# Start-up loads, gain transposes and the output-projection pipeline reordered across engines

A Trainium2 kernel in raw Bass, reviewed for correctness before it was run.

## The reference

~~~python
import math
import jax, jax.numpy as jnp
from jax import lax
import numpy as np
D_MODEL = 1024
BATCH = 1
SEQ = 1024
DEPTH = 1
CHUNK = 64
D_MIX = D_MODEL
D_A = D_MIX // 2
H_A = 4
C_A = D_A // H_A
MIX_BLOCK = 128
D_B = D_MIX - D_A
HEAD_DIM = 64
H_B = D_B // HEAD_DIM
KV_B = 2
GQA = H_B // KV_B
WINDOW = 128
WIN_CHUNKS = WINDOW // CHUNK
N_BUCKETS = 32
MAX_DISTANCE = 128
IN_WIDTH = 2 * D_A + D_B + 2 * KV_B * HEAD_DIM
D_FF = -(-8 * D_MODEL // (3 * 256)) * 256
EPS = 1e-6
NEG = -1e30
kernel_name = "hybrid_sgu_swa_sink_t5_trunk"
def rms_norm(x, g):
    xf = x.astype(jnp.float32)
    y = xf * lax.rsqrt(jnp.mean(xf * xf, axis=-1, keepdims=True) + EPS)
    return (y * g.astype(jnp.float32)).astype(x.dtype)
def layer_norm(x, g, b):
    xf = x.astype(jnp.float32)
    mu = jnp.mean(xf, axis=-1, keepdims=True)
    var = jnp.mean(jnp.square(xf - mu), axis=-1, keepdims=True)
    y = (xf - mu) * lax.rsqrt(var + EPS)
    return (y * g.astype(jnp.float32) + b.astype(jnp.float32)).astype(x.dtype)
def t5_bucket(rel):
    nb = N_BUCKETS // 2
    bucket = (rel > 0).astype(jnp.int32) * nb
    n = jnp.abs(rel)
    max_exact = nb // 2
    large = max_exact + (jnp.log(jnp.maximum(n, 1).astype(jnp.float32) / max_exact)
                         / math.log(MAX_DISTANCE / max_exact) * (nb - max_exact)).astype(jnp.int32)
    large = jnp.minimum(large, nb - 1)
    return bucket + jnp.where(n < max_exact, n, large)
def spatial_gating(u, v, ln_g, ln_b, w_s, b_s):
    B, S, _ = v.shape
    u = jax.nn.gelu(u)
    v = layer_norm(jax.nn.gelu(v), ln_g, ln_b)
    vb = v.reshape(B, S // MIX_BLOCK, MIX_BLOCK, H_A, C_A)
    chunk_id = jnp.arange(MIX_BLOCK) // CHUNK
    mask = chunk_id[:, None] >= chunk_id[None, :]
    w = jnp.where(mask[None], w_s, jnp.zeros_like(w_s))
    mixed = jnp.einsum('hpq,bnqhc->bnphc', w, vb) + b_s.T[None, None, :, :, None]
    return u * mixed.reshape(B, S, D_A)
def window_sink_attention(q, k, v, sinks, rel_bias):
    B, S = q.shape[:2]
    NC = S // CHUNK
    W = WIN_CHUNKS * CHUNK
    qc = q.reshape(B, NC, CHUNK, KV_B, GQA, HEAD_DIM)
    def band(t):
        tc = t.reshape(B, NC, CHUNK, KV_B, HEAD_DIM)
        tp = jnp.pad(tc, ((0, 0), (WIN_CHUNKS - 1, 0), (0, 0), (0, 0), (0, 0)))
        return jnp.concatenate([tp[:, s:s + NC] for s in range(WIN_CHUNKS)], axis=2)
    kb, vb = band(k), band(v)
    logits = jnp.einsum('bnqkgd,bnjkd->bnkgqj', qc, kb,
                        preferred_element_type=jnp.float32) * (HEAD_DIM ** -0.5)
    qpos = jnp.arange(CHUNK)[:, None]
    jpos = jnp.arange(W)[None, :]
    rel = jpos - (WIN_CHUNKS - 1) * CHUNK - qpos
    bias = rel_bias[t5_bucket(rel)].astype(jnp.float32)
    bias = bias.transpose(2, 0, 1).reshape(KV_B, GQA, CHUNK, W)
    key_abs = jnp.arange(NC)[:, None] * CHUNK + jpos - (WIN_CHUNKS - 1) * CHUNK
    valid = key_abs >= 0
    logits = jnp.where(valid[None, :, None, None, None, :], logits + bias, NEG)
    sink = sinks.astype(jnp.float32).reshape(1, 1, KV_B, GQA, 1, 1)
    m = jnp.maximum(jnp.max(logits, axis=-1, keepdims=True), sink)
    p = jnp.exp(logits - m)
    denom = jnp.sum(p, axis=-1, keepdims=True) + jnp.exp(sink - m)
    out = jnp.einsum('bnkgqj,bnjkd->bnqkgd', (p / denom).astype(v.dtype), vb)
    return out.reshape(B, S, H_B * HEAD_DIM)
def setup_inputs(seed: int = 0) -> dict:
    key = jax.random.key(seed)
    ks = jax.random.split(key, 18)
    f32 = jnp.float32
    nrm = lambda k, shape, s: jax.random.normal(k, shape, f32) * s
    return {
        "x": nrm(ks[0], (BATCH, SEQ, D_MODEL), 1.0),
        "mix_norm_g": 1.0 + nrm(ks[1], (DEPTH, D_MODEL), 0.05),
        "w_in": nrm(ks[2], (DEPTH, D_MODEL, IN_WIDTH), D_MODEL ** -0.5),
        "sgu_ln_g": 1.0 + nrm(ks[3], (DEPTH, D_A), 0.05),
        "sgu_ln_b": nrm(ks[4], (DEPTH, D_A), 0.02),
        "sgu_w": nrm(ks[5], (DEPTH, H_A, MIX_BLOCK, MIX_BLOCK), MIX_BLOCK ** -0.5),
        "sgu_b": 1.0 + nrm(ks[6], (DEPTH, H_A, MIX_BLOCK), 0.1),
        "sinks": nrm(ks[7], (DEPTH, H_B), 0.5),
        "rel_bias": nrm(ks[8], (N_BUCKETS, H_B), 0.5),
        "group_norm_g": 1.0 + nrm(ks[9], (DEPTH, D_MIX), 0.05),
        "w_out": nrm(ks[10], (DEPTH, D_MIX, D_MODEL), D_MIX ** -0.5),
        "ffn_norm_g": 1.0 + nrm(ks[11], (DEPTH, D_MODEL), 0.05),
        "w_gate": nrm(ks[12], (DEPTH, D_MODEL, D_FF), D_MODEL ** -0.5),
        "w_up": nrm(ks[13], (DEPTH, D_MODEL, D_FF), D_MODEL ** -0.5),
        "w_down": nrm(ks[14], (DEPTH, D_FF, D_MODEL), D_FF ** -0.5),
        "final_norm_g": 1.0 + nrm(ks[15], (D_MODEL,), 0.05),
    }
def reference(x, mix_norm_g, w_in, sgu_ln_g, sgu_ln_b, sgu_w, sgu_b, sinks, rel_bias,
              group_norm_g, w_out, ffn_norm_g, w_gate, w_up, w_down, final_norm_g):
    B, S, _ = x.shape
    splits = [D_A, 2 * D_A, 2 * D_A + D_B, 2 * D_A + D_B + KV_B * HEAD_DIM]
    for l in range(DEPTH):
        h = rms_norm(x, mix_norm_g[l])
        proj = h @ w_in[l]
        u_a, v_a, q, k, v = jnp.split(proj, splits, axis=-1)
        y_a = spatial_gating(u_a, v_a, sgu_ln_g[l], sgu_ln_b[l], sgu_w[l], sgu_b[l])
        y_b = window_sink_attention(q.reshape(B, S, H_B, HEAD_DIM),
                                    k.reshape(B, S, KV_B, HEAD_DIM),
                                    v.reshape(B, S, KV_B, HEAD_DIM),
                                    sinks[l], rel_bias)
        y_a = rms_norm(y_a, group_norm_g[l, :D_A])
        y_b = rms_norm(y_b, group_norm_g[l, D_A:])
        x = x + jnp.concatenate([y_a, y_b], axis=-1) @ w_out[l]
        h = rms_norm(x, ffn_norm_g[l])
        x = x + (jax.nn.silu(h @ w_gate[l]) * (h @ w_up[l])) @ w_down[l]
    return rms_norm(x, final_norm_g)
_drawn_inputs = setup_inputs
def setup_inputs(seed=0):
    import zlib
    import numpy as np
    out = dict(_drawn_inputs(seed))
    spreads = {}
    factors = {'sgu_ln_g': 11.454, 'sgu_ln_b': 27.865, 'sinks': 46.696, 'sgu_b': 3.105}
    for name, (base, spread) in spreads.items():
        noise = np.random.default_rng([zlib.crc32(name.encode()), seed]).standard_normal(out[name].shape)
        drawn = base * np.exp(spread * noise) if base else spread * noise
        out[name] = __import__('jax').numpy.asarray(drawn.astype(out[name].dtype))
    for name, factor in factors.items():
        out[name] = (out[name] * factor).astype(out[name].dtype)
    return out
~~~

## The kernel before

This version passed the check below.

Parts that the change does not touch are left out, as marked.

~~~python
import concourse.bass as bass
from concourse import mybir
from contextlib import ExitStack
def bucket_runs(chunk, window, n_buckets, max_distance):
    nb = n_buckets // 2
    exact = nb // 2
    assert max_distance == exact * 2 ** ((nb - exact) // 2)
    def bucket(rel):
        n = abs(rel)
        far = n if n < exact else min(exact + (n * n // (exact * exact)).bit_length() - 1, nb - 1)
        return (nb if rel > 0 else 0) + far
    runs = []
    for at, rel in enumerate(range(1 - window, chunk)):
        if runs and runs[-1][0] == bucket(rel):
            runs[-1][2] = at + 1
        else:
            runs.append([bucket(rel), at, at + 1])
    return runs
def hybrid_trunk_layer(nc, x, mix_norm_g, w_in, sgu_ln_g, sgu_ln_b, sgu_w, sgu_b, sinks, rel_bias,
                       group_norm_g, w_out, ffn_norm_g, w_gate, w_up, w_down, final_norm_g, out):
    F32, F32R = mybir.dt.float32, mybir.dt.float32r
    ALU, ACT, AX = mybir.AluOpType, mybir.ActivationFunctionType, mybir.AxisListType
    P = 128
    ROWS, D = x.shape
    T = ROWS // P
    K = D // P
    DA = sgu_ln_g.shape[0]
    HA, CA = sgu_w.shape[0], DA // sgu_w.shape[0]
    NBUCK, HB = rel_bias.shape
    DH = (D - DA) // HB
    KV = 2
    G = HB // KV
    CH = 64
    WIN = 2 * CH
    KW = CH + P
    NKV = 2 * KV * DH
    FT = w_gate.shape[1] // P
    IT = FT // 2
    HALF = ROWS // 2
    EPS, NEG = 1e-6, -1e30
    SCALE = DH ** -0.5
    C = 512
    BASE = -(-(nc.sbuf_usable_end - nc.sbuf_bytes_remaining) // 64) * 64
    def at(name, offset, shape, dtype=F32):
        return nc.alloc_sbuf_tensor_at(name, shape, dtype, offset=BASE + offset)
    HALFW = K * C * 4
    KVW = K * NKV * 4
    WQ, WKV = 0, 2 * HALFW
    WU = WKV + 2 * KVW
    WV = WU + 2 * HALFW
    Y0 = WV + 2 * HALFW
    ST = Y0 + T * D * 4
    TILE = K * P * 4
# ... lines 54 to 63 left out
    Y = at("Y", Y0, [P, T, D])
# ... lines 65 to 69 left out
    SM = ST + 5 * TILE + P * 4
# ... lines 71 to 89 left out
    pTB = nxt("pTB", [CH, HB, P])
    ln_g, ln_b = nxt("ln_g", [P, DA]), nxt("ln_b", [P, DA])
    sgu_wT = nxt("sgu_wT", [P, HA, P])
    assert BASE + o[0] <= nc.sbuf_usable_end
    sgu_raw = at("sgu_raw", P1, [P, HA, P])
    rel_rep = at("rel_rep", P1 + DA * 4, [CH, NBUCK, HB])
    vecs = at("vecs", P1 + 2 * DA * 4, [3 * K + HA, P])
    h2_lo = at("h2_lo", P1, [P, K, ROWS], F32R)
    gu_at = [P1 + K * ROWS * 4, WKV + 2 * TILE, WQ, WQ + 2 * TILE]
    gu_hi = [at(f"gu_hi{n}", a, [P, K, P], F32R) for n, a in enumerate(gu_at)]
    gu_lo = [at(f"gu_lo{n}", a + TILE, [P, K, P], F32R) for n, a in enumerate(gu_at)]
    dn_hi = [at(f"dn_hi{n}", WQ + (4 + 2 * n) * TILE, [P, D], F32R) for n in range(2)]
    dn_lo = [at(f"dn_lo{n}", WQ + (5 + 2 * n) * TILE, [P, D], F32R) for n in range(2)]
    a_hi = [at(f"a_hi{n}", WU + 2 * n * TILE, [P, ROWS], F32R) for n in range(2)]
    a_lo = [at(f"a_lo{n}", WU + (2 * n + 1) * TILE, [P, ROWS], F32R) for n in range(2)]
    junk = at("junk", WU + 4 * TILE, [P, D])
    fin_g = at("fin_g", WU + 5 * TILE, [P, D])
    sg = at("sg", WKV, [P, C])
    act = at("act", WKV + C * 4, [P, C])
    assert BASE + gu_at[0] + 2 * TILE <= nc.sbuf_usable_end and WKV + 4 * TILE <= WU
    gains = small[:, 0:3 * K + HA]
    mix_g, grp_g, ffn_g, b_s = (small[:, a:b] for a, b in
                                ((0, K), (K, 2 * K), (2 * K, 3 * K), (3 * K, 3 * K + HA)))
    c0 = [32]
    def cols(n):
        c0[0] += n
        assert c0[0] <= 256
        return small[:, c0[0] - n:c0[0]]
    neg_sink, smax, neg_m, sink_d, den, sink_e, rden = (cols(HB) for _ in range(7))
    st_x, mv_x, ms_x, rstd_x = cols(12), cols(2), cols(2), cols(1)
    st_v, mv_v, ms_v, rstd_v = cols(6), cols(2), cols(1), cols(1)
    st_y, mv_y, ms_y, rstd_y = cols(12), cols(4), cols(4), cols(2 * T)
    st_2, mv_2, ms_2, rstd_2 = cols(12), cols(2), cols(2), cols(1)
    ssq, ms_f, rstd_f, minus_half = cols(T), cols(1), cols(T), cols(1)
    bias_dram = nc.dram_tensor("bias_by_offset", [CH, HB, KW], F32, kind="Internal")
    xt = x.rearrange("(t p) d -> t p d", p=P)
    ot = out.rearrange("(t p) d -> t p d", p=P)
    w_in_k = w_in.rearrange("(k p) n -> p k n", p=P)
    w_out_k = w_out.rearrange("(k p) n -> p k n", p=P)
    w_gate_k = w_gate.rearrange("(k p) n -> p k n", p=P)
    w_up_k = w_up.rearrange("(k p) n -> p k n", p=P)
    w_down_f = w_down.rearrange("(f p) n -> f p n", p=P)
    PIECES = [(c, k, n) for c, n in (("q", 2), ("kv", 4), ("u", 2), ("v", 2)) for k in range(0, K, n)]
    AFTER = {c: 1 + max(i for i, p in enumerate(PIECES) if p[0] == c) for c in w_col}
    NP = len(PIECES)
    NWO = K
    with ExitStack() as ctx:
        ps = ctx.enter_context(nc.psum_tensor("ps", [P, 8, C], F32))
        def sem(name):
            return ctx.enter_context(nc.semaphore(name))
        vecs_in, sgu_in, rel_in, sinks_in, ln_in = (sem(n) for n in ("vecs_in", "sgu_in", "rel_in", "sinks_in", "ln_in"))
        bias_out, bias_in, fin_in = sem("bias_out"), sem("bias_in"), sem("fin_in")
        ident_set, ident_ready, half_ready, zero_ready = (sem(n) for n in ("ident_set", "ident_ready", "half_ready", "zero_ready"))
        rel_built, neg_set, setup_T, gains_ready, wT_ready, sinks_ready, wT_copied = (
            sem(n) for n in ("rel_built", "neg_set", "setup_T", "gains_ready", "wT_ready", "sinks_ready", "wT_copied"))
        win_in = [sem(f"win_in{n}") for n in range(T)]
        win_hi, win_split = sem("win_hi"), sem("win_split")
# ... lines 147 to 164 left out
            sem(n) for n in ("gu_done", "silu_ready", "act_ready", "a_hi_ready", "a_ready", "down_done", "acc_ready"))
        ssq_ready, fin_mse, fin_rstd, fin_ready, stored = (sem(n) for n in ("ssq_ready", "fin_mse", "fin_rstd", "fin_ready", "stored"))
        block = ctx.enter_context(nc.Block())
        @block.sync
        def _(sp):
            sp.dma_start(xs[:], xt[0]).then_inc(x_in, 16)
            for n, (c, k, nk) in enumerate(PIECES):
                if n >= T:
                    sp.wait_ge(win_split, n - T + 1)
                width = w_hi[c].shape[2]
                sp.dma_start(Y[:, n % T, :].rearrange("p (k n) -> p k n", k=nk),
                             w_in_k[:, k:k + nk, w_col[c]:w_col[c] + width]).then_inc(win_in[n % T], 16)
            with sp.Fori(1, T) as r:
                sp.wait_ge(hT_T, 2 * r)
                sp.wait_ge(x_stats, r)
                sp.dma_start(xs[:], xt[bass.ds(r, 1)].rearrange("a p d -> (a p) d")).then_inc(x_in, 16)
            sp.wait_ge(hT_T, 2 * T)
            sp.wait_ge(x_stats, T)
            sp.dma_start(xs[:], xt[0]).then_inc(x_in, 16)
            def ring_load(n, src, nk=1):
                dst = ring[:, n % 2, :].rearrange("p (k n) -> p k n", k=nk) if nk > 1 else ring[:, n % 2, :]
                sp.dma_start(dst, src).then_inc(ring_in[n % 2], 16)
            for n in range(NWO):
                if n >= 2:
                    sp.wait_ge(ring_split, n - 1)
                h, k = n // (K // 2), 2 * (n % (K // 2))
                ring_load(n, w_out_k[:, k:k + 2, h * C:(h + 1) * C], 2)
            def ffn_piece(i, s):
                sp.wait_ge(ring_split, 6 * i + NWO + s - 1)
                if s < 4:
                    src = (w_gate_k, w_up_k)[s % 2][:, :, bass.ds((2 * i + s // 2) * P, P)]
# ... lines 196 to 200 left out
            with sp.Fori(1, T) as r:
                sp.wait_ge(x2_ready, 2 * r)
                sp.dma_start(xs[:], xt[bass.ds(r, 1)].rearrange("a p d -> (a p) d")).then_inc(x_in, 16)
            for s in range(2, 6):
                ffn_piece(0, s)
            sp.wait_ge(o_done, 2 * T)
            sp.dma_start(fin_g[:], final_norm_g.partition_broadcast(P)).then_inc(fin_in, 16)
            with sp.Fori(1, IT) as i:
                for s in range(6):
                    ffn_piece(i, s)
            for r in range(T):
                sp.wait_ge(fin_ready, r + 1)
                sp.dma_start(ot[r], Y[:, r, :]).then_inc(stored, 16)
            sp.wait_ge(stored, 16 * T)
        @block.gpsimd
        def _(pool):
            nc.gpsimd.memset(ident[:], 0.0).then_inc(ident_set, 1)
            nc.gpsimd.memset(minus_half, -0.5).then_inc(half_ready, 1)
            pool.wait_ge(ident_set, 1)
            nc.gpsimd.affine_select(out=ident[:], in_=ident[:], compare_op=ALU.not_equal, fill=1.0, base=0,
                                    pattern=[[-1, P]], channel_multiplier=1).then_inc(ident_ready, 1)
            nc.gpsimd.memset(kT[:, 0:CH], 0.0).then_inc(zero_ready, 1)
            nc.gpsimd.memset(vB[:], 0.0).then_inc(zero_ready, 1)
            def wait_apart(sem, value):
                value = value if isinstance(value, int) else pool.lower_val(value)
                pool.wait_ge(half_ready, 1)
                pool.wait_ge(sem, value)
            def rms_rstd(mv, ms, t_ready, e_ready, out_ap, out_sem, n, groups=1):
                for g in range(groups):
# ... lines 230 to 299 left out
        def _(pe):
            mm = nc.tensor.matmul
            def split_mm(dst, lhs, rhs, start, stop):
                mm(dst, lhs[0], rhs[0], start=start, stop=False)
                mm(dst, lhs[0], rhs[1], start=False, stop=False)
                return mm(dst, lhs[1], rhs[0], start=False, stop=stop)
            pe.wait_ge(ident_ready, 1)
            def rows_T(src):
                for half in range(2):
                    for k in range(4):
# ... lines 310 to 312 left out
            def project(c, r, bank, first, ks=range(K)):
                width = w_hi[c].shape[2]
                for k in ks:
# ... lines 316 to 319 left out
                    if c == "q" and k in (0, K // 2):
                        pe.wait_ge(hT_ready, 2 * r + (1 if k == 0 else 2))
                    last = split_mm(ps[:, bank, 0:width], (hT_hi[:, k], hT_lo[:, k]),
                                    (w_hi[c][:, k], w_lo[c][:, k]), k == 0, k == K - 1)
# ... lines 324 to 347 left out
            def qk_transposed(r):
                for t in range(G):
                    nc.tensor.transpose(ps[:, 4, t * P:(t + 1) * P], q_sb[:, t].rearrange("p g d -> p (g d)"), ident[:])
                pe.wait_ge(kv_ready, r + 1)
                nc.tensor.transpose(ps[:, 2, 0:P], kv_sb[:, 0:KV * DH], ident[:]).then_inc(qk_T, 1)
            def logits(r):
                pe.wait_ge(qT_ready, r + 1)
# ... lines 355 to 361 left out
            def tile(r, first=False, last=False):
                if not first:
                    pe.wait_ge(u_ready, r)
                project("q", r, 0, first).then_inc(q_proj, 1)
                if first:
                    pe.wait_ge(sgu_in, 16)
                    for h in range(HA):
                        t = nc.tensor.transpose(ps[:, 5, h * P:(h + 1) * P], sgu_raw[:, h, :], ident[:])
                    t.then_inc(setup_T, 1)
                if not first:
                    spatial(r - 1)
                    pe.wait_ge(v_ready, r)
                project("kv", r, 1, first).then_inc(kv_proj, 1)
                if not first:
                    probs_T(r - 1)
                pe.wait_ge(q_ready, r + 1)
                project("u", r, 0, first).then_inc(u_proj, 1)
                if first:
                    pe.wait_ge(gains_ready, 1)
                    pe.wait_ge(wT_ready, 1)
                else:
                    values(r - 1)
                qk_transposed(r)
                project("v", r, 1, first, range(4)).then_inc(hT_half_used, 1)
                if not last:
                    pe.wait_ge(x_in, 16 * r + 32)
                    if not first:
                        pe.wait_ge(ya_ready, r)
                    rows_T(xs)
                else:
                    pe.wait_ge(yn_ready, 1)
                    pe.wait_ge(ya_ready, r)
                    rows_T(yn)
                project("v", r, 1, first, range(4, K)).then_inc(v_proj, 1)
                if not first:
                    pe.wait_ge(yb_ready, r)
                logits(r)
            pe.wait_ge(x_in, 16)
            rows_T(xs)
            pe.wait_ge(vecs_in, 64)
            nc.tensor.transpose(ps[:, 4, 0:3 * K + HA], vecs[:], ident[0:3 * K + HA, 0:3 * K + HA]).then_inc(setup_T, 1)
            tile(0, first=True)
            with pe.Fori(1, T - 1) as r:
                tile(r)
            tile(T - 1, last=True)
            def out_half(r, h, ks=range(K)):
                for k in ks:
                    if h == 0 and k in (0, K // 2):
                        pe.wait_ge(hT_ready, 2 * T + 2 * r + (1 if k == 0 else 2))
                    last = split_mm(ps[:, h, :], (hT_hi[:, k], hT_lo[:, k]), (wo_hi[h][:, k], wo_lo[h][:, k]), k == 0, k == K - 1)
                return last
# ... lines 413 to 418 left out
                    last.then_inc(h2_T, 1)
            def out_tile(r, first=False, last=False):
                if first:
                    pe.wait_ge(u_ready, T)
                    pe.wait_ge(ring_split, NWO // 2)
                else:
                    pe.wait_ge(x2_ready, 2 * r)
                out_half(r, 0).then_inc(o_done, 1)
                if first:
                    spatial(T - 1)
                    probs_T(T - 1)
                    pe.wait_ge(v_ready, T)
                    pe.wait_ge(ring_split, NWO)
                out_half(r, 1, range(4)).then_inc(hT_half_used, 1)
                if not first:
                    if isinstance(r, int) and r == 1:
                        pe.wait_ge(yb_ready, T)
                    else:
                        pe.wait_ge(h2_ready, K * (r - 1))
                    h2_transposed(r - 1)
                if not last:
                    pe.wait_ge(yn_ready, r + 2)
                    if first:
                        pe.wait_ge(ya_ready, T)
                    rows_T(yn)
                out_half(r, 1, range(4, K)).then_inc(o_done, 1)
                if first:
                    values(T - 1)
            out_tile(0, first=True)
            out_tile(1)
            with pe.Fori(2, T - 1) as r:
                out_tile(r)
            out_tile(T - 1, last=True)
            def gate_up(i, n, first=False):
                jj, half = n % 2, n // 2
                if first and n == 0:
                    pe.wait_ge(h2_ready, K * T // 2)
                    pe.wait_ge(x2_ready, 2 * T)
                elif first and n == 1:
                    pe.wait_ge(h2_ready, K * T)
                else:
                    pe.wait_ge(act_ready, 4 * i + n - 1)
                if half == 0:
                    pe.wait_ge(ring_split, 6 * i + NWO + 2 * jj + 2)
                rows = slice(half * HALF, (half + 1) * HALF)
                for w in range(2):
# ... lines 465 to 471 left out
                last.then_inc(gu_done, 1)
            def down(i, first=False):
                pe.wait_ge(ring_split, 6 * i + NWO + 6)
                for r in range(T):
                    if r == 0:
# ... lines 477 to 492 left out
                for n in range(4):
                    gate_up(i, n)
                down(i)
        @block.scalar
        def _(act_e):
            actv = nc.scalar.activation
            act_e.dma_start(vecs[0:K, :], mix_norm_g.rearrange("(k p) -> k p", p=P)).then_inc(vecs_in, 16)
            act_e.dma_start(vecs[K:2 * K, :], group_norm_g.rearrange("(k p) -> k p", p=P)).then_inc(vecs_in, 16)
            act_e.dma_start(vecs[2 * K:3 * K, :], ffn_norm_g.rearrange("(k p) -> k p", p=P)).then_inc(vecs_in, 16)
            act_e.dma_start(vecs[3 * K:3 * K + HA, :], sgu_b).then_inc(vecs_in, 16)
            act_e.dma_start(sgu_raw[:], sgu_w.rearrange("h p q -> p h q")).then_inc(sgu_in, 16)
            act_e.dma_start(rel_rep[:].rearrange("p b h -> p (b h)"),
                            rel_bias.rearrange("b h -> (b h)").partition_broadcast(CH)).then_inc(rel_in, 16)
            act_e.dma_start(neg_sink, sinks.partition_broadcast(P)).then_inc(sinks_in, 16)
            act_e.dma_start(ln_g[:], sgu_ln_g.partition_broadcast(P)).then_inc(ln_in, 16)
            act_e.dma_start(ln_b[:], sgu_ln_b.partition_broadcast(P)).then_inc(ln_in, 16)
            def win_piece(n):
                c, k, nk = PIECES[n]
                width = w_hi[c].shape[2]
                act_e.wait_ge(win_in[n % T], 16 * (n // T + 1))
                for j in range(nk):
                    last = actv(w_hi[c][:, k + j, :], Y[:, n % T, j * width:(j + 1) * width], ACT.Copy, scale=mix_g[:, k + j:k + j + 1])
                last.then_inc(win_hi, 1)
            def hT_half(half):
                return actv(hT_hi[:, 4 * half:4 * half + 4, :].rearrange("p k n -> p (k n)"), ps[:, 6 + half, :], ACT.Copy)
            def probabilities(r):
                for g in range(KV):
                    act_e.wait_ge(negm_ready, 2 * r + g + 1)
# ... lines 521 to 523 left out
                act_e.wait_ge(sinkd_ready, r + 1)
                actv(sink_e, sink_d, ACT.Exp).then_inc(sinke_ready, 1)
            def probs_to_sbuf(r):
                for g in range(KV):
                    act_e.wait_ge(p_T, 2 * r + g + 1)
                    actv(pTA[:, g * G:(g + 1) * G, :].rearrange("p h n -> p (h n)"), ps[:, 2 + 2 * g, :], ACT.Copy).then_inc(pTA_ready, 1)
            def next_rows(n, second):
                act_e.wait_ge(hT_half_used, n)
                act_e.wait_ge(hT_T, 2 * n + 1)
                hT_half(0).then_inc(hT_hi_ready, 1)
                second()
                act_e.wait_ge(hT_T, 2 * n + 2)
                hT_half(1).then_inc(hT_hi_ready, 1)
            act_e.wait_ge(hT_T, 1)
            hT_half(0).then_inc(hT_hi_ready, 1)
            act_e.wait_ge(hT_T, 2)
            hT_half(1).then_inc(hT_hi_ready, 1)
            act_e.wait_ge(gains_ready, 1)
            for n in range(AFTER["kv"]):
                win_piece(n)
            def wo_piece(n):
                h, k = n // (K // 2), 2 * (n % (K // 2))
                act_e.wait_ge(ring_in[n % 2], 16 * (n // 2 + 1))
                for j in range(2):
                    last = actv(wo_hi[h][:, k + j, :], ring[:, n % 2, j * C:(j + 1) * C], ACT.Copy, scale=grp_g[:, k + j:k + j + 1])
                last.then_inc(ring_hi, 1)
            def tile(r, first=False, last=False):
# ... lines 551 to 553 left out
                act_e.wait_ge(q_proj, r + 1)
                actv(q_sb[:], ps[:, 0, :].rearrange("p (g t d) -> p t g d", g=KV, t=G), ACT.Copy, scale=rstd_x).then_inc(q_ready, 1)
                if first:
                    win_piece(AFTER["kv"])
                    win_piece(AFTER["kv"] + 1)
                    act_e.wait_ge(rel_built, 1)
                    act_e.dma_start(bias_dram.ap()[:, :, 0:CH + WIN - 1], s_sb[0:CH, :, 0:CH + WIN - 1]).then_inc(bias_out, 16)
                if last:
                    wo_piece(0)
                    wo_piece(1)
                act_e.wait_ge(kv_proj, r + 1)
                if not first:
                    act_e.wait_ge(vwin_ready, r)
                actv(kv_sb[:], ps[:, 1, 0:NKV], ACT.Copy, scale=rstd_x).then_inc(kv_ready, 1)
                if first:
                    for n in range(AFTER["kv"] + 2, NP):
                        win_piece(n)
                    act_e.wait_ge(bias_out, 16)
                    skew = bass.AP(tensor=bias_dram, offset=CH - 1, ap=[[HB * KW - 1, CH], [KW, HB], [1, WIN]])
                    act_e.dma_start(bias[0:CH, :, 0:WIN], skew).then_inc(bias_in, 16)
                    act_e.dma_start(bias[CH:P, :, KW - WIN:KW], skew).then_inc(bias_in, 16)
                else:
                    probs_to_sbuf(r - 1)
                if last:
                    wo_piece(2)
                act_e.wait_ge(u_proj, r + 1)
                if first:
                    act_e.wait_ge(wT_copied, 1)
                else:
                    act_e.wait_ge(ya_ready, r)
                actv(u_sb[:], ps[:, 0, :], ACT.Gelu_apprx_tanh, scale=rstd_x).then_inc(u_ready, 1)
                if last:
                    wo_piece(3)
                act_e.wait_ge(qk_T, r + 1)
                actv(qT[:].rearrange("p t n -> p (t n)"), ps[:, 4, :], ACT.Copy).then_inc(qT_ready, 1)
                if last:
                    wo_piece(4)
                next_rows(r + 1, lambda: act_e.wait_ge(v_proj, r + 1))
                if first:
                    act_e.wait_ge(rel_built, 1)
                else:
                    act_e.wait_ge(vn_ready, r)
                actv(v_sb[:], ps[:, 1, :], ACT.Gelu_apprx_tanh, scale=rstd_x).then_inc(v_ready, 1)
            tile(0, first=True)
            with act_e.Fori(1, T - 1) as r:
                tile(r)
            tile(T - 1, last=True)
            wo_piece(5)
            probabilities(T - 1)
            wo_piece(6)
            wo_piece(7)
            def h2_split(r):
                for k in range(K):
                    if k % 4 == 0:
                        act_e.wait_ge(h2_T, 2 * r + k // 4 + 1)
                    actv(h2_hi[:, k, bass.ds(r * P, P)], ps[:, 2 + k // 4, (k % 4) * P:(k % 4 + 1) * P], ACT.Copy,
                         scale=ffn_g[:, k:k + 1]).then_inc(h2_hi_ready, 1)
            def ffn_hi(i, s):
                act_e.wait_ge(ring_in[s % 2], (3 * i + NWO // 2 + s // 2 + 1) * 16)
                dst = gu_hi[s][:].rearrange("p k n -> p (k n)") if s < 4 else dn_hi[s - 4][:]
                actv(dst, ring[:, s % 2, :], ACT.Copy).then_inc(ring_hi, 1)
            probs_to_sbuf(T - 1)
            next_rows(T + 1, lambda: act_e.wait_ge(o_done, 2))
            act_e.wait_ge(pv_done, T)
            ffn_hi(0, 0)
            ffn_hi(0, 1)
            with act_e.Fori(1, T - 1) as r:
                h2_split(r - 1)
                next_rows(r + T + 1, lambda: act_e.wait_ge(o_done, 2 * r + 2))
            h2_split(T - 2)
            ffn_hi(0, 2)
            ffn_hi(0, 3)
            h2_split(T - 1)
            def gated(i, j):
                n, jj, half = 4 * i + j, j % 2, j // 2
                cols = slice(half * HALF, (half + 1) * HALF)
                act_e.wait_ge(gu_done, n + 1)
                if not (isinstance(n, int) and n == 0):
                    act_e.wait_ge(act_ready, n)
                actv(sg[:], ps[:, 2 * jj, :], ACT.Silu).then_inc(silu_ready, 1)
                act_e.wait_ge(act_ready, n + 1)
                actv(a_hi[jj][:, cols], act[:], ACT.Copy).then_inc(a_hi_ready, 1)
            def pair(i, first=False, last=False):
                for j in range(4):
                    gated(i, j)
# ... lines 639 to 652 left out
            for r in range(T):
                act_e.wait_ge(acc_ready, 2 * T * (IT - 1) + 2 * r + 2)
                if r:
                    act_e.wait_ge(ssq_ready, r)
                actv(junk[:], Y[:, r, :], ACT.Square, accum_out=ssq[:, r:r + 1]).then_inc(ssq_ready, 1)
        @block.vector
        def _(dve):
            tt, ts, stt = nc.vector.tensor_tensor, nc.vector.tensor_scalar, nc.vector.scalar_tensor_tensor
            copy = nc.vector.tensor_copy
            def wait_apart(sem, value):
                value = value if isinstance(value, int) else dve.lower_val(value)
                dve.wait_ge(zero_ready, 2)
                dve.wait_ge(sem, value)
            def row_stats(src, st, mv, parts, bn, done, n):
                for j in range(parts):
                    last = nc.vector.bn_stats(st[:, 6 * j:6 * j + 6], src[j])
# ... lines 669 to 671 left out
            def x_statistics(r):
                wait_apart(x_in, 16 * r + 16)
                row_stats([xs[:, 0:C], xs[:, C:D]], st_x, mv_x, 2, x_bn, x_stats, r + 1)
            def rows_lo(n, half):
                dve.wait_ge(hT_hi_ready, 2 * n + half + 1)
                flat = slice(4 * half, 4 * half + 4)
# ... lines 678 to 683 left out
                for j in range(nk):
                    last = stt(w_lo[c][:, k + j, :], Y[:, n % T, j * width:(j + 1) * width], mix_g[:, k + j:k + j + 1],
                               w_hi[c][:, k + j, :].bitcast(F32), ALU.mult, ALU.subtract)
                last.then_inc(win_split, 1)
            x_statistics(0)
            rows_lo(0, 0)
            dve.wait_ge(setup_T, 1)
            copy(gains, ps[:, 4, 0:3 * K + HA]).then_inc(gains_ready, 1)
            rows_lo(0, 1)
            dve.wait_ge(gains_ready, 1)
            for n in range(AFTER["kv"]):
                win_piece(n)
            dve.wait_ge(setup_T, 2)
            copy(sgu_wT[:].rearrange("p h n -> p (h n)"), ps[:, 5, :]).then_inc(wT_copied, 1)
            dve.wait_ge(wT_copied, 1)
            nc.vector.memset(sgu_wT[CH:P, :, 0:CH], 0.0).then_inc(wT_ready, 1)
            for n in range(AFTER["kv"], AFTER["u"]):
                win_piece(n)
            dve.wait_ge(sinks_in, 16)
            ts(neg_sink, neg_sink, -1.0, None, ALU.mult).then_inc(sinks_ready, 1)
            def add_bias(r, first=False):
                if first:
                    dve.wait_ge(bias_in, 32)
# ... lines 707 to 714 left out
                if first:
                    dve.wait_ge(s_ready, 2)
                    nc.vector.memset(s_sb[:, :, 0:CH], NEG).then_inc(s_ready, 1)
            def maxima(r, first=False):
                dve.wait_ge(s_ready, 3 if first else 2 * r + 3)
                for g in range(KV):
                    heads = slice(g * G, (g + 1) * G)
                    nc.vector.tensor_reduce(smax[:, heads], s_sb[:, heads, :], AX.X, ALU.max).then_inc(s_max, 1)
                for g in range(KV):
                    heads = slice(g * G, (g + 1) * G)
                    dve.wait_ge(s_max, 2 * r + g + 1)
                    stt(neg_m[:, heads], smax[:, heads], -1.0, neg_sink[:, heads], ALU.mult, ALU.min).then_inc(negm_ready, 1)
                dve.wait_ge(negm_ready, 2 * r + 2)
                tt(sink_d, neg_m, neg_sink, ALU.subtract).then_inc(sinkd_ready, 1)
            def v_statistics(r):
                wait_apart(v_ready, r + 1)
                row_stats([v_sb[:]], st_v, mv_v, 1, v_bn, v_stats, r + 1)
            def v_centre(r):
                dve.wait_ge(v_rstd, r + 1)
                ts(vn[:], v_sb[:], mv_v[:, 0:1], rstd_v, ALU.subtract, ALU.mult).then_inc(v_centred, 1)
            def gate_rows(r):
                dve.wait_ge(mix_done, r + 1)
                for h in range(HA):
                    cs = slice(h * CA, (h + 1) * CA)
                    last = stt(Y[:, bass.ds(r, 1), cs].rearrange("p a n -> p (a n)"), ps[:, 7, cs], b_s[:, h:h + 1],
                               u_sb[:, cs], ALU.add, ALU.mult)
                last.then_inc(ya_ready, 1)
            def probs_to_sbuf(r):
                for g in range(KV):
                    dve.wait_ge(p_T, 2 * r + g + 1)
                    copy(pTB[:, g * G:(g + 1) * G, :].rearrange("p h n -> p (h n)"), ps[0:CH, 3 + 2 * g, :]).then_inc(pTB_ready, 1)
            def denominators(r):
                dve.wait_ge(p_ready, 2 * r + 2)
# ... lines 748 to 751 left out
            def attended(r):
# ... lines 753 to 757 left out
                wait_apart(yb_ready, r + 1)
                dve.wait_ge(ya_ready, r + 1)
                for g in range(2):
                    last = nc.vector.bn_stats(st_y[:, 6 * g:6 * g + 6], yr[:, g * DA:(g + 1) * DA])
# ... lines 762 to 765 left out
                last.then_inc(y_stats, 1)
            def keys_and_values(r, first=False):
                dve.wait_ge(kv_ready, r + 1)
                if not first:
                    dve.wait_ge(pv_done, r)
                copy(vA[0:CH, :], vB[:]).then_inc(v_kept, 1)
                copy(vA[CH:P, :], kv_sb[0:CH, KV * DH:NKV])
                dve.wait_ge(v_kept, r + 1)
                copy(vB[:], kv_sb[CH:P, KV * DH:NKV]).then_inc(vwin_ready, 1)
                dve.wait_ge(qk_T, r + 1)
                if not first:
                    copy(kT[:, 0:CH], kT[:, P:KW]).then_inc(k_kept, 1)
                    dve.wait_ge(k_kept, r)
                copy(kT[:, CH:KW], ps[:, 2, 0:P]).then_inc(kT_ready, 1)
            def yn_tile(r):
                dve.wait_ge(y_rstd, r + 1)
                dve.wait_ge(hT_T, 2 * r + 2 * T)
                yr = Y[:, bass.ds(r, 1), :].rearrange("p a n -> p (a n)")
                for g in range(2):
                    last = ts(yn[:, g * DA:(g + 1) * DA], yr[:, g * DA:(g + 1) * DA], rstd_y[:, bass.ds(2 * r + g, 1)], None, ALU.mult)
                last.then_inc(yn_ready, 1)
            def wo_piece(n):
                h, k = n // (K // 2), 2 * (n % (K // 2))
                dve.wait_ge(ring_hi, n + 1)
                for j in range(2):
                    last = stt(wo_lo[h][:, k + j, :], ring[:, n % 2, j * C:(j + 1) * C], grp_g[:, k + j:k + j + 1],
                               wo_hi[h][:, k + j, :].bitcast(F32), ALU.mult, ALU.subtract)
                last.then_inc(ring_split, 1)
            def tile(r, first=False, last=False):
                if not first:
# ... lines 796 to 806 left out
                        win_piece(n)
                else:
                    probs_to_sbuf(r - 1)
                    denominators(r - 1)
                if last:
                    wo_piece(2)
                if not first:
                    attended(r - 1)
                keys_and_values(r, first)
                if last:
                    wo_piece(3)
                    wo_piece(4)
                else:
                    dve.wait_ge(x_rstd, r + 1)
                    x_statistics(r + 1)
                rows_lo(r + 1, 0)
                rows_lo(r + 1, 1)
                v_statistics(r)
            tile(0, first=True)
            tile(1)
            with dve.Fori(2, T - 1) as r:
                tile(r)
            tile(T - 1, last=True)
            add_bias(T - 1)
            v_centre(T - 1)
            maxima(T - 1)
            for n in range(5, 8):
                wo_piece(n)
            def residual(r, h):
                dve.wait_ge(o_done, 2 * r + h + 1)
                if h == 0:
                    dve.wait_ge(x_in, 16 * r + 16 * (T + 1))
                yr = Y[:, bass.ds(r, 1), :].rearrange("p a n -> p (a n)")
                tt(yr[:, h * C:(h + 1) * C], ps[:, h, :], xs[:, h * C:(h + 1) * C], ALU.add).then_inc(x2_ready, 1)
            def normalise(r):
                wait_apart(x2_ready, 2 * r + 2)
                yr = Y[:, bass.ds(r, 1), :].rearrange("p a n -> p (a n)")
                row_stats([yr[:, 0:C], yr[:, C:D]], st_2, mv_2, 2, x2_bn, x2_stats, r + 1)
# ... lines 845 to 847 left out
                ts(x2n[:], yr, rstd_2, None, ALU.mult).then_inc(x2n_ready, 1)
            def h2_split(r):
                for k in range(K):
                    if k % 4 == 0:
                        dve.wait_ge(h2_hi_ready, K * r + k + 4)
                    cs = bass.ds(r * P, P)
                    stt(h2_lo[:, k, cs], ps[:, 2 + k // 4, (k % 4) * P:(k % 4 + 1) * P], ffn_g[:, k:k + 1],
                        h2_hi[:, k, cs].bitcast(F32), ALU.mult, ALU.subtract).then_inc(h2_ready, 1)
            def ffn_lo(i, s):
                dve.wait_ge(ring_hi, 6 * i + NWO + s + 1)
                if s < 4:
                    flat = lambda a: a[s][:].rearrange("p k n -> p (k n)")
                    dst, hi = flat(gu_lo), flat(gu_hi)
                else:
                    dst, hi = dn_lo[s - 4][:], dn_hi[s - 4][:]
                tt(dst, ring[:, s % 2, :], hi.bitcast(F32), ALU.subtract).then_inc(ring_split, 1)
            residual(0, 0)
            gate_rows(T - 1)
            probs_to_sbuf(T - 1)
            denominators(T - 1)
            yn_tile(1)
            rows_lo(T + 1, 0)
            rows_lo(T + 1, 1)
            residual(0, 1)
            attended(T - 1)
            normalise(0)
            ffn_lo(0, 0)
            ffn_lo(0, 1)
            with dve.Fori(1, T - 1) as r:
                yn_tile(r + 1)
                residual(r, 0)
                h2_split(r - 1)
                rows_lo(r + T + 1, 0)
                rows_lo(r + T + 1, 1)
                residual(r, 1)
                normalise(r)
            residual(T - 1, 0)
            h2_split(T - 2)
            residual(T - 1, 1)
            normalise(T - 1)
            ffn_lo(0, 2)
            ffn_lo(0, 3)
            h2_split(T - 1)
# ... lines 891 to 904 left out
            def final(r):
                dve.wait_ge(fin_rstd, r + 1)
                stt(Y[:, r, :], Y[:, r, :], rstd_f[:, r:r + 1], fin_g[:], ALU.mult, ALU.mult).then_inc(fin_ready, 1)
            def pair(i, first=False, last=False):
                for j in range(4):
                    gated(i, j)
# ... lines 911 to 933 left out
_INS = ["x", "mix_norm_g", "w_in", "sgu_ln_g", "sgu_ln_b", "sgu_w", "sgu_b", "sinks", "rel_bias",
        "group_norm_g", "w_out", "ffn_norm_g", "w_gate", "w_up", "w_down", "final_norm_g"]
def kernel(**inputs):
# ... lines 937 to 942 left out
    for name in _INS:
# ... lines 944 to 947 left out
        args.append(nc.dram_tensor(f"in_{name}", a.shape, _mybir.dt.from_np(a.dtype), kind="ExternalInput").ap())
    shape = arrays["in_x"].shape
    out = nc.dram_tensor("out_0", shape, _mybir.dt.float32, kind="ExternalOutput").ap()
# ... lines 951 to 954 left out
~~~

## The change

The change shortens the start of the kernel and tightens the output-projection phase. The mix-norm gain gets its own small tile, load, transpose and semaphore, so that splitting `w_in` no longer waits for the other gains, and several small loads move from the ScalarE queue to the Sync queue between weight pieces. The `w_out` pieces are split earlier in the last mixer tile. In `out_tile` the TensorE waits for one bank at a time and transposes the next rows before the FFN rows, with ScalarE and VectorE reordered to match.

~~~diff
--- before.py
+++ after.py
@@ -92,9 +92,10 @@
     sgu_wT = nxt("sgu_wT", [P, HA, P])
     assert BASE + o[0] <= nc.sbuf_usable_end
     sgu_raw = at("sgu_raw", P1, [P, HA, P])
     rel_rep = at("rel_rep", P1 + DA * 4, [CH, NBUCK, HB])
-    vecs = at("vecs", P1 + 2 * DA * 4, [3 * K + HA, P])
+    vecs = at("vecs", P1 + 2 * DA * 4, [2 * K + HA, P])
+    mix_vec = at("mix_vec", P1 + 2 * DA * 4 + P * 4, [K, P])
     h2_lo = at("h2_lo", P1, [P, K, ROWS], F32R)
     gu_at = [P1 + K * ROWS * 4, WKV + 2 * TILE, WQ, WQ + 2 * TILE]
     gu_hi = [at(f"gu_hi{n}", a, [P, K, P], F32R) for n, a in enumerate(gu_at)]
     gu_lo = [at(f"gu_lo{n}", a + TILE, [P, K, P], F32R) for n, a in enumerate(gu_at)]
@@ -106,9 +107,9 @@
     fin_g = at("fin_g", WU + 5 * TILE, [P, D])
     sg = at("sg", WKV, [P, C])
     act = at("act", WKV + C * 4, [P, C])
     assert BASE + gu_at[0] + 2 * TILE <= nc.sbuf_usable_end and WKV + 4 * TILE <= WU
-    gains = small[:, 0:3 * K + HA]
+    gains = small[:, K:3 * K + HA]
     mix_g, grp_g, ffn_g, b_s = (small[:, a:b] for a, b in
                                 ((0, K), (K, 2 * K), (2 * K, 3 * K), (3 * K, 3 * K + HA)))
     c0 = [32]
     def cols(n):
@@ -119,9 +120,9 @@
     st_x, mv_x, ms_x, rstd_x = cols(12), cols(2), cols(2), cols(1)
     st_v, mv_v, ms_v, rstd_v = cols(6), cols(2), cols(1), cols(1)
     st_y, mv_y, ms_y, rstd_y = cols(12), cols(4), cols(4), cols(2 * T)
     st_2, mv_2, ms_2, rstd_2 = cols(12), cols(2), cols(2), cols(1)
-    ssq, ms_f, rstd_f, minus_half = cols(T), cols(1), cols(T), cols(1)
+    ssq, ms_f, rstd_f, minus_half, junk_col = cols(T), cols(1), cols(T), cols(1), cols(1)
     bias_dram = nc.dram_tensor("bias_by_offset", [CH, HB, KW], F32, kind="Internal")
     xt = x.rearrange("(t p) d -> t p d", p=P)
     ot = out.rearrange("(t p) d -> t p d", p=P)
     w_in_k = w_in.rearrange("(k p) n -> p k n", p=P)
@@ -136,8 +137,9 @@
     with ExitStack() as ctx:
         ps = ctx.enter_context(nc.psum_tensor("ps", [P, 8, C], F32))
         def sem(name):
             return ctx.enter_context(nc.semaphore(name))
+        mix_vec_in, mix_T, mix_ready = sem("mix_vec_in"), sem("mix_T"), sem("mix_ready")
         vecs_in, sgu_in, rel_in, sinks_in, ln_in = (sem(n) for n in ("vecs_in", "sgu_in", "rel_in", "sinks_in", "ln_in"))
         bias_out, bias_in, fin_in = sem("bias_out"), sem("bias_in"), sem("fin_in")
         ident_set, ident_ready, half_ready, zero_ready = (sem(n) for n in ("ident_set", "ident_ready", "half_ready", "zero_ready"))
         rel_built, neg_set, setup_T, gains_ready, wT_ready, sinks_ready, wT_copied = (
@@ -167,9 +169,17 @@
         block = ctx.enter_context(nc.Block())
         @block.sync
         def _(sp):
             sp.dma_start(xs[:], xt[0]).then_inc(x_in, 16)
+            small_loads = {1: [(rel_rep[:].rearrange("p b h -> p (b h)"),
+                                rel_bias.rearrange("b h -> (b h)").partition_broadcast(CH), rel_in)],
+                           4: [(sgu_raw[:], sgu_w.rearrange("h p q -> p h q"), sgu_in),
+                               (neg_sink, sinks.partition_broadcast(P), sinks_in)],
+                           8: [(ln_g[:], sgu_ln_g.partition_broadcast(P), ln_in),
+                               (ln_b[:], sgu_ln_b.partition_broadcast(P), ln_in)]}
             for n, (c, k, nk) in enumerate(PIECES):
+                for dst, src, arrived in small_loads.get(n, []):
+                    sp.dma_start(dst, src).then_inc(arrived, 16)
                 if n >= T:
                     sp.wait_ge(win_split, n - T + 1)
                 width = w_hi[c].shape[2]
                 sp.dma_start(Y[:, n % T, :].rearrange("p (k n) -> p k n", k=nk),
@@ -367,8 +377,11 @@
                     pe.wait_ge(sgu_in, 16)
                     for h in range(HA):
                         t = nc.tensor.transpose(ps[:, 5, h * P:(h + 1) * P], sgu_raw[:, h, :], ident[:])
                     t.then_inc(setup_T, 1)
+                    pe.wait_ge(vecs_in, 48)
+                    pe.wait_ge(mix_ready, 1)
+                    nc.tensor.transpose(ps[:, 4, 0:2 * K + HA], vecs[:], ident[0:2 * K + HA, 0:2 * K + HA]).then_inc(setup_T, 1)
                 if not first:
                     spatial(r - 1)
                     pe.wait_ge(v_ready, r)
                 project("kv", r, 1, first).then_inc(kv_proj, 1)
@@ -397,10 +410,10 @@
                     pe.wait_ge(yb_ready, r)
                 logits(r)
             pe.wait_ge(x_in, 16)
             rows_T(xs)
-            pe.wait_ge(vecs_in, 64)
-            nc.tensor.transpose(ps[:, 4, 0:3 * K + HA], vecs[:], ident[0:3 * K + HA, 0:3 * K + HA]).then_inc(setup_T, 1)
+            pe.wait_ge(mix_vec_in, 16)
+            nc.tensor.transpose(ps[:, 4, 0:K], mix_vec[:], ident[0:K, 0:K]).then_inc(mix_T, 1)
             tile(0, first=True)
             with pe.Fori(1, T - 1) as r:
                 tile(r)
             tile(T - 1, last=True)
@@ -421,27 +434,32 @@
                 if first:
                     pe.wait_ge(u_ready, T)
                     pe.wait_ge(ring_split, NWO // 2)
                 else:
+                    pe.wait_ge(x2_ready, 2 * r - 1)
+                out_half(r, 0).then_inc(o_done, 1)
+                if first:
+                    spatial(T - 1)
+                    pe.wait_ge(v_ready, T)
+                    pe.wait_ge(ring_split, 3 * NWO // 4)
+                else:
                     pe.wait_ge(x2_ready, 2 * r)
-                out_half(r, 0).then_inc(o_done, 1)
-                if first:
-                    spatial(T - 1)
+                out_half(r, 1, range(4)).then_inc(hT_half_used, 1)
+                if first:
                     probs_T(T - 1)
-                    pe.wait_ge(v_ready, T)
+                if not last:
+                    pe.wait_ge(yn_ready, r + 2)
+                    if first:
+                        pe.wait_ge(ya_ready, T)
+                    rows_T(yn)
+                if first:
                     pe.wait_ge(ring_split, NWO)
-                out_half(r, 1, range(4)).then_inc(hT_half_used, 1)
-                if not first:
+                else:
                     if isinstance(r, int) and r == 1:
                         pe.wait_ge(yb_ready, T)
                     else:
                         pe.wait_ge(h2_ready, K * (r - 1))
                     h2_transposed(r - 1)
-                if not last:
-                    pe.wait_ge(yn_ready, r + 2)
-                    if first:
-                        pe.wait_ge(ya_ready, T)
-                    rows_T(yn)
                 out_half(r, 1, range(4, K)).then_inc(o_done, 1)
                 if first:
                     values(T - 1)
             out_tile(0, first=True)
@@ -495,18 +513,14 @@
                 down(i)
         @block.scalar
         def _(act_e):
             actv = nc.scalar.activation
-            act_e.dma_start(vecs[0:K, :], mix_norm_g.rearrange("(k p) -> k p", p=P)).then_inc(vecs_in, 16)
-            act_e.dma_start(vecs[K:2 * K, :], group_norm_g.rearrange("(k p) -> k p", p=P)).then_inc(vecs_in, 16)
-            act_e.dma_start(vecs[2 * K:3 * K, :], ffn_norm_g.rearrange("(k p) -> k p", p=P)).then_inc(vecs_in, 16)
-            act_e.dma_start(vecs[3 * K:3 * K + HA, :], sgu_b).then_inc(vecs_in, 16)
-            act_e.dma_start(sgu_raw[:], sgu_w.rearrange("h p q -> p h q")).then_inc(sgu_in, 16)
-            act_e.dma_start(rel_rep[:].rearrange("p b h -> p (b h)"),
-                            rel_bias.rearrange("b h -> (b h)").partition_broadcast(CH)).then_inc(rel_in, 16)
-            act_e.dma_start(neg_sink, sinks.partition_broadcast(P)).then_inc(sinks_in, 16)
-            act_e.dma_start(ln_g[:], sgu_ln_g.partition_broadcast(P)).then_inc(ln_in, 16)
-            act_e.dma_start(ln_b[:], sgu_ln_b.partition_broadcast(P)).then_inc(ln_in, 16)
+            act_e.wait_ge(half_ready, 1)
+            actv(junk_col, minus_half, ACT.Copy)
+            act_e.dma_start(mix_vec[:], mix_norm_g.rearrange("(k p) -> k p", p=P)).then_inc(mix_vec_in, 16)
+            act_e.dma_start(vecs[0:K, :], group_norm_g.rearrange("(k p) -> k p", p=P)).then_inc(vecs_in, 16)
+            act_e.dma_start(vecs[K:2 * K, :], ffn_norm_g.rearrange("(k p) -> k p", p=P)).then_inc(vecs_in, 16)
+            act_e.dma_start(vecs[2 * K:2 * K + HA, :], sgu_b).then_inc(vecs_in, 16)
             def win_piece(n):
                 c, k, nk = PIECES[n]
                 width = w_hi[c].shape[2]
                 act_e.wait_ge(win_in[n % T], 16 * (n // T + 1))
@@ -537,9 +551,9 @@
             act_e.wait_ge(hT_T, 1)
             hT_half(0).then_inc(hT_hi_ready, 1)
             act_e.wait_ge(hT_T, 2)
             hT_half(1).then_inc(hT_hi_ready, 1)
-            act_e.wait_ge(gains_ready, 1)
+            act_e.wait_ge(mix_ready, 1)
             for n in range(AFTER["kv"]):
                 win_piece(n)
             def wo_piece(n):
                 h, k = n // (K // 2), 2 * (n % (K // 2))
@@ -575,21 +589,24 @@
                 else:
                     probs_to_sbuf(r - 1)
                 if last:
                     wo_piece(2)
+                    wo_piece(3)
                 act_e.wait_ge(u_proj, r + 1)
                 if first:
                     act_e.wait_ge(wT_copied, 1)
                 else:
                     act_e.wait_ge(ya_ready, r)
                 actv(u_sb[:], ps[:, 0, :], ACT.Gelu_apprx_tanh, scale=rstd_x).then_inc(u_ready, 1)
-                if last:
-                    wo_piece(3)
                 act_e.wait_ge(qk_T, r + 1)
                 actv(qT[:].rearrange("p t n -> p (t n)"), ps[:, 4, :], ACT.Copy).then_inc(qT_ready, 1)
                 if last:
                     wo_piece(4)
-                next_rows(r + 1, lambda: act_e.wait_ge(v_proj, r + 1))
+                def v_is_projected():
+                    if last:
+                        wo_piece(5)
+                    act_e.wait_ge(v_proj, r + 1)
+                next_rows(r + 1, v_is_projected)
                 if first:
                     act_e.wait_ge(rel_built, 1)
                 else:
                     act_e.wait_ge(vn_ready, r)
@@ -597,12 +614,11 @@
             tile(0, first=True)
             with act_e.Fori(1, T - 1) as r:
                 tile(r)
             tile(T - 1, last=True)
-            wo_piece(5)
-            probabilities(T - 1)
             wo_piece(6)
             wo_piece(7)
+            probabilities(T - 1)
             def h2_split(r):
                 for k in range(K):
                     if k % 4 == 0:
                         act_e.wait_ge(h2_T, 2 * r + k // 4 + 1)
@@ -617,10 +633,12 @@
             act_e.wait_ge(pv_done, T)
             ffn_hi(0, 0)
             ffn_hi(0, 1)
             with act_e.Fori(1, T - 1) as r:
-                h2_split(r - 1)
-                next_rows(r + T + 1, lambda: act_e.wait_ge(o_done, 2 * r + 2))
+                def half_is_used():
+                    h2_split(r - 1)
+                    act_e.wait_ge(o_done, 2 * r + 2)
+                next_rows(r + T + 1, half_is_used)
             h2_split(T - 2)
             ffn_hi(0, 2)
             ffn_hi(0, 3)
             h2_split(T - 1)
@@ -686,15 +704,16 @@
                                w_hi[c][:, k + j, :].bitcast(F32), ALU.mult, ALU.subtract)
                 last.then_inc(win_split, 1)
             x_statistics(0)
             rows_lo(0, 0)
-            dve.wait_ge(setup_T, 1)
-            copy(gains, ps[:, 4, 0:3 * K + HA]).then_inc(gains_ready, 1)
+            dve.wait_ge(mix_T, 1)
+            copy(mix_g, ps[:, 4, 0:K]).then_inc(mix_ready, 1)
             rows_lo(0, 1)
-            dve.wait_ge(gains_ready, 1)
+            dve.wait_ge(mix_ready, 1)
             for n in range(AFTER["kv"]):
                 win_piece(n)
             dve.wait_ge(setup_T, 2)
+            copy(gains, ps[:, 4, 0:2 * K + HA]).then_inc(gains_ready, 1)
             copy(sgu_wT[:].rearrange("p h n -> p (h n)"), ps[:, 5, :]).then_inc(wT_copied, 1)
             dve.wait_ge(wT_copied, 1)
             nc.vector.memset(sgu_wT[CH:P, :, 0:CH], 0.0).then_inc(wT_ready, 1)
             for n in range(AFTER["kv"], AFTER["u"]):
@@ -809,18 +828,20 @@
                     probs_to_sbuf(r - 1)
                     denominators(r - 1)
                 if last:
                     wo_piece(2)
+                    wo_piece(3)
                 if not first:
                     attended(r - 1)
                 keys_and_values(r, first)
                 if last:
-                    wo_piece(3)
                     wo_piece(4)
                 else:
                     dve.wait_ge(x_rstd, r + 1)
                     x_statistics(r + 1)
                 rows_lo(r + 1, 0)
+                if last:
+                    wo_piece(5)
                 rows_lo(r + 1, 1)
                 v_statistics(r)
             tile(0, first=True)
             tile(1)
@@ -829,10 +850,10 @@
             tile(T - 1, last=True)
             add_bias(T - 1)
             v_centre(T - 1)
             maxima(T - 1)
-            for n in range(5, 8):
-                wo_piece(n)
+            wo_piece(6)
+            wo_piece(7)
             def residual(r, h):
                 dve.wait_ge(o_done, 2 * r + h + 1)
                 if h == 0:
                     dve.wait_ge(x_in, 16 * r + 16 * (T + 1))
@@ -870,18 +891,22 @@
             rows_lo(T + 1, 1)
             residual(0, 1)
             attended(T - 1)
             normalise(0)
-            ffn_lo(0, 0)
-            ffn_lo(0, 1)
-            with dve.Fori(1, T - 1) as r:
+            def out_tile(r, first=False):
                 yn_tile(r + 1)
                 residual(r, 0)
+                if first:
+                    ffn_lo(0, 0)
+                    ffn_lo(0, 1)
+                rows_lo(r + T + 1, 0)
                 h2_split(r - 1)
-                rows_lo(r + T + 1, 0)
                 rows_lo(r + T + 1, 1)
                 residual(r, 1)
                 normalise(r)
+            out_tile(1, first=True)
+            with dve.Fori(2, T - 1) as r:
+                out_tile(r)
             residual(T - 1, 0)
             h2_split(T - 2)
             residual(T - 1, 1)
             normalise(T - 1)
~~~

## The check

The check is the build for the chip, then a run in the instruction-level simulator with its race detector on. The run must end, and the outputs must be finite and agree with the reference within bounds. The ways it can end:

A. it passes
B. a data race: two accesses to the same memory (SBUF, PSUM or DRAM) that nothing orders, a PSUM bank conflict among them
C. a semaphore race: a wait that different increments can meet, or an increment or clear that is not ordered with a wait and can change what the wait sees
D. deadlock or hang: instructions wait on each other for ever, whether the build finds the cycle, the simulator stops, or the run times out
E. NaN or inf turns up in an output or on the way
F. wrong values: finite, but they differ from the reference by more than the check allows
G. a read of memory that was never written or still holds another tile's data, or an access out of bounds
H. the build refuses the kernel: no space, an operand or instruction that the hardware rules do not allow, or a check of the builder such as low-precision accumulation
I. the chip stops the program with an error

## The review, before the run

Values used: T = 8, K = 8, HA = 4, NWO = 8. The fourteen `w_in` pieces have `AFTER["kv"]` = 6.

**Gains in PSUM bank 4.**
- The `mix_vec` transpose increments `mix_T`. VectorE copies columns 0:8 and increments `mix_ready`.
- TensorE waits for `mix_ready` before the 20-column `vecs` transpose overwrites bank 4. VectorE reads that after `setup_T` 2, and the increments are sgu first, then `vecs`.
- `qk_transposed(0)` reuses bank 4 only after `gains_ready`.
- `small[:, K:3K+HA]` is 20 columns in the order group, ffn, `sgu_b`, which matches the three loads. `vecs_in` reaches 48.

**ScalarE no longer waits on `gains_ready`.** Its first read of `grp_g` is in the last tile. By then it has passed `qk_T` 1, which TensorE posts after waiting on `gains_ready`. VectorE waits on the same `qk_T` before `gate_rows` reads `b_s`.

**Start-up cycle.** TensorE stops in tile 0 on `sgu_in`, `vecs_in` and `mix_ready`. VectorE splits six pieces before `setup_T` 2, and q needs only four. Sync issues the sgu load at n = 4, before its first blocking wait at n = 8. No cycle.

**`w_out` ring, two slots.** Sync loads piece n after `ring_split` n-1.
- ScalarE piece 3 needs VectorE piece 1, which precedes piece 2 in ring order.
- Piece 5 sits between `hT_half(0)` and the `v_proj` wait. It needs `ring_split` 4, given before `attended`.
- Pieces 6 and 7 need splits 5 and 6, both given before `rows_lo(T, 1)`. ScalarE may therefore run them ahead of `probabilities(T - 1)`.
- Pieces 4 and 5, the second half, still follow `u_proj` T. Piece 3 belongs to the first half, whose pieces 0 to 2 were already written after `q_proj`.

**`out_tile` banks.**
- Bank 0 is freed by `residual(r-1, 0)`, at count 2r-1. Bank 1 is freed by `residual(r-1, 1)`, at 2r. Both waits match.
- For r = 0, `3 * NWO // 4` = 6 covers pieces 4 and 5, which hold k 0 to 3 of half 1. `NWO` is awaited before k 4 to 7.
- Banks 6 and 7 are free for `rows_T(yn)`, because `out_half(r, 0)` has waited for both `hT_ready` counts. For r = 0, `ya_ready` T covers the spatial output in bank 7.
- Banks 2 and 3 keep their `yb_ready` T or `h2_ready` K(r-1) guard.

**Loop order, trip r.**
- TensorE: `rows_T`, `h2_transposed(r-1)`, rest of half 1.
- ScalarE: `hT_half(0)`, `h2_split(r-1)`, wait `o_done` 2r+2, `hT_half(1)`.
- VectorE: `rows_lo` 0, `h2_split(r-1)`, `rows_lo` 1, `residual(r, 1)`.
- `x2n_ready` r comes from the previous trip and `yn_tile(r+1)` leads the trip, so nothing closes a loop.
- `normalise(r)` rewrites `x2n` after `h2_split(r-1)`, hence after its transposes.
- VectorE trip 1 plus `Fori(2, T - 1)` gives h2 rows 0 to 5, as on ScalarE.
- `ffn_hi(0, 2)` reuses WQ after `h2_T` of row T-2, which TensorE posts after the last `out_half(·, 0)`.

**`ffn_lo(0, 0)` and `(0, 1)` moved later.** Sync needs `ring_split` 9 only after its xs loop, so the delay is harmless.

**Semaphores.** `ring_split`, `x2_ready` and `setup_T` each have one incrementing engine in the shown code. `ln_in` is still two loads, and sgu, rel and sinks one each.

**Other.** `cols` ends near 187 of 256. `junk_col` has no reader, and `minus_half` is read after `half_ready`. Arithmetic is unchanged.

**Least trusted place.** `vecs` and `mix_vec` overlay an early buffer at `P1 + 2 * DA * 4`, whose definition is not shown. `vecs` is now read after `q_proj` is posted. If `q_sb` lay there, ScalarE's write would race the transpose. The guards `wT_copied` before `u_sb` and `rel_built` before `v_sb` place those two in the first two DA-wide slots. `vn` is then the natural third, first written by VectorE well after `setup_T` 2, which is safe.

Chances: A 80%, B 9%, C 2%, D 4%, E 1%, F 2%, G 1%, H 1%, I 0%.

Forecast: A.

## The result

The version passed the check.

## Which parts matter

Each of these was run through the same check:

- the change without its part at lines 171 to 425 (from `for n, (c, k, nk) in enumerate(PIECES):`) of the kernel before: was refused by the build ("AssertionError: matmul contraction dimension (K) mismatch: lhsT has 20, rhs has 28 /   line 965, in kernel: hybrid_trunk_layer(nc, *args, out) /   line 301, in hybrid_trunk_layer: @block.tensor")
- the change without its part at lines 429 to 541 (from `probs_T(T - 1)`) of the kernel before: was refused by the build ("IndexError: slice (Some(16), Some(24), None) for dimension 0 is out of range [0, 20] for [20, 128] /   line 975, in kernel: hybrid_trunk_layer(nc, *args, out) /   line 509, in hybrid_trunk_layer: @block.scalar")
- the change without its part at lines 621 to 813 (from `h2_split(r - 1)`) of the kernel before: was refused by the build ("AssertionError: tensor_copy free size mismatch: AP[0] has 20 elements per partition, AP[1] has 28 elements per partition /   line 972, in kernel: hybrid_trunk_layer(nc, *args, out) /   line 674, in hybrid_trunk_layer: @block.vector")

## Why

The check passed. The three part-removal runs all stopped at the build, so they show only that the 20-column gains layout must change together. The transpose gave "lhsT has 20, rhs has 28", the ScalarE loads sliced 16 to 24 of a 20-row `vecs`, and the VectorE copy had 20 against 28. They test no ordering. What follows is read from the code, with T = K = NWO = 8, and every slip named below was not run.

**Bank 4 at start-up.** Two transposes write bank 4.
- The first posts `mix_T`. VectorE waits for it, runs `copy(mix_g, ps[:, 4, 0:K])` and posts `mix_ready`.
- TensorE has `pe.wait_ge(mix_ready, 1)` before the 20-column `vecs` transpose, which overwrites the same columns. This orders the overwrite behind the copy.
- `setup_T` now counts sgu first and `vecs` second, and VectorE reads both after count 2. A wait for 1 before the `gains` copy would have let it read too early.
- Three 16-step loads raise `vecs_in` to 48. A wait left at 64 would never have been met.

**Output banks.** TensorE reuses bank 0 after `pe.wait_ge(x2_ready, 2 * r - 1)` and bank 1 after `pe.wait_ge(x2_ready, 2 * r)`. `residual` posts once per half, so residual(r-1, 0) is count 2r-1 and residual(r-1, 1) is count 2r. With 2r-1 at both places, nothing would have ordered the new bank 1 product behind residual(r-1, 1).

**First output tile.** `pe.wait_ge(ring_split, 3 * NWO // 4)` asks for 6 pieces. Pieces 4 and 5 hold k 0 to 3 of the second half. All 8 are awaited before `range(4, K)`. The wait for 6 states the need for pieces 4 and 5 directly, but it may be redundant: VectorE runs `wo_piece(4)` and `wo_piece(5)` before `rows_lo(T, 1)`, and `out_half(0, 0)` has already waited for the `hT_ready` count that follows those rows.

**`probs_T(T - 1)` against `yn_ready`.** In `out_tile(0)` TensorE calls `probs_T(T - 1)`, then waits for `yn_ready` 2. VectorE runs `probs_to_sbuf(T - 1)`, which waits on `p_T`, then `denominators(T - 1)`, then `yn_tile(1)`, which posts `yn_ready` 2. Had `probs_T` been moved below the `yn_ready` wait, TensorE would have waited for VectorE and VectorE for TensorE.

**Later output tiles.** TensorE runs `rows_T(yn)`, then `h2_transposed(r - 1)`, then the rest of half 1.
- ScalarE follows that order: `hT_half(0)`, `h2_split(r - 1)`, the wait for `o_done` 2r+2, `hT_half(1)`.
- `hT_half(0)` may overwrite k 0 to 3 because `hT_half_used` reaches r+T+1 only after `out_half(r, 1, range(4))`.
- `yn_tile(r + 1)` waits for `hT_T` 2r+2T+2. That is the total after output tile r-1: two at the start, sixteen from the mixer tiles and two per output tile. VectorE therefore does not wait for the current trip.

**`w_out` ring.** Sync loads piece n after `ring_split` n-1. ScalarE's piece 5 needs `ring_split` 4, which VectorE gives before `attended`. Pieces 6 and 7 need 5 and 6, given by pieces 4 and 5 in the last mixer tile. ScalarE may therefore run them before `probabilities(T - 1)`.

**Not settled.** The evidence does not tell which of these guards is strictly needed. The `mix_ready` wait on TensorE may already follow from the weight splits, since part of `project` is left out. Which buffers share bytes with `vecs`, `mix_vec` and the `wo_hi` tiles is also only partly printed; there the clean race-detector run is the evidence. No timing is shown.

## On a chip

Nothing shown here ran on a chip or measured time. The Trainium skill's page "PSUM — Partial Sum Buffer" says that two engines on one bank and quadrant at once raise an error and damage data, so the new bank hand-overs rest on these waits there too; its page "ScalarE: Activation LUTs" gives table error budgets for exp and several other functions, and how close the simulator comes to them is not shown.

## The review in hindsight

The forecast was right. The deciding steps were the per-bank counts, "Bank 0 is freed by `residual(r-1, 0)`, at count 2r-1", and the ring counts for pieces 3 and 5 to 7, each of which met a wait in the code. The 20-column layout it checked is the only point that the part-removal runs touch.

There is one real gap. The review traced the loop order for a general trip r, but did not trace the first output tile across engines after `probs_T(T - 1)` moved. That call feeds VectorE's `probs_to_sbuf(T - 1)`, which stands before `yn_tile(1)`, so its place ahead of the `yn_ready` wait had to be checked for a cycle. The place it trusted least, the overlay of `vecs` and `mix_vec`, rested on an inference about buffers that are not printed. The race detector reported nothing there.

## What to carry to other kernels

When a packed tile is split, its row count, the identity slice, the load slices and the copy out must change together; each of the three partial versions here was refused by the build. The build's shape checks do not stand in for the orderings: recount every wait whose increments moved, such as a load total that falls from 64 to 48 or a wait now made per bank. When a call moves within one engine's program, list what the other engines must do before they can post the next thing that engine waits for, and do the first trip separately from the loop.
